# Start-up of the hybrid layer: order and queues of the first loads, size of the first weight pieces, PE warm-up

A Trainium2 kernel in Tile, reviewed for correctness before it was run.

## The reference

~~~python
import math
import jax, jax.numpy as jnp
from jax import lax
import numpy as np
D_MODEL = 2048
BATCH = 1
SEQ = 512
DEPTH = 1
N_META = 16
ATTN_WIDTH = D_MODEL // 2
CONV_WIDTH = D_MODEL - ATTN_WIDTH
HEAD_DIM = 128
N_ATTN_HEADS = ATTN_WIDTH // HEAD_DIM
CONV_K = 3
D_FF = -(-(8 * D_MODEL) // (3 * 256)) * 256
Q_BLOCK = 128
IN_COLS = 3 * ATTN_WIDTH + 3 * CONV_WIDTH
EPS = 1e-6
kernel_name = "hymba_stickbreak_shortconv_swiglu"
def _rmsnorm(x, g):
    xf = x.astype(jnp.float32)
    y = xf * lax.rsqrt(jnp.mean(xf * xf, axis=-1, keepdims=True) + EPS)
    return (y * g.astype(jnp.float32)).astype(x.dtype)
def _stick_breaking_block(q_blk, k_ctx, v_ctx, q_start):
    nq = q_blk.shape[1]
    nk = k_ctx.shape[1]
    z = jnp.einsum('bqhd,bkhd->bhqk', q_blk.astype(jnp.float32),
                   k_ctx.astype(jnp.float32)) / math.sqrt(HEAD_DIM)
    qpos = q_start + jnp.arange(nq)
    kpos = jnp.arange(nk)
    causal = kpos[None, :] < qpos[:, None]
    log_beta = jax.nn.log_sigmoid(z)
    log_keep = jnp.where(causal, jax.nn.log_sigmoid(-z), 0.0)
    log_pass = lax.cumsum(log_keep, axis=3, reverse=True) - log_keep
    w = jnp.where(causal, jnp.exp(log_beta + log_pass), 0.0)
    o = jnp.einsum('bhqk,bkhd->bqhd', w, v_ctx.astype(jnp.float32))
    return o.astype(q_blk.dtype)
def _stick_breaking_attention(q, k, v):
    bounds = [(0, N_META)] + [(N_META + i * Q_BLOCK, N_META + (i + 1) * Q_BLOCK)
                              for i in range(SEQ // Q_BLOCK)]
    outs = [_stick_breaking_block(q[:, s:e], k[:, :e], v[:, :e], s) for s, e in bounds]
    return jnp.concatenate(outs, axis=1)
def _causal_dwconv(u, w):
    rhs = w[:, None, :].astype(u.dtype)
    return lax.conv_general_dilated(
        u, rhs, window_strides=(1,), padding=[(CONV_K - 1, 0)],
        dimension_numbers=('NWC', 'WIO', 'NWC'), feature_group_count=u.shape[-1])
def setup_inputs(seed: int = 0) -> dict:
    key = jax.random.key(seed)
    ks = jax.random.split(key, 16)
    f32 = jnp.float32
    def gain(k, shape):
        return 1.0 + 0.02 * jax.random.normal(k, shape, f32)
    return {
        "x": jax.random.normal(ks[0], (BATCH, SEQ, D_MODEL), f32),
        "meta_tokens": jax.random.normal(ks[1], (N_META, D_MODEL), f32),
        "g_mix": gain(ks[2], (DEPTH, D_MODEL)),
        "w_in": jax.random.normal(ks[3], (DEPTH, D_MODEL, IN_COLS), f32) * D_MODEL ** -0.5,
        "g_q": gain(ks[4], (DEPTH, HEAD_DIM)),
        "g_k": gain(ks[5], (DEPTH, HEAD_DIM)),
        "conv_w": jax.random.normal(ks[6], (DEPTH, CONV_K, CONV_WIDTH), f32) * CONV_K ** -0.5,
        "g_attn_out": gain(ks[7], (DEPTH, ATTN_WIDTH)),
        "g_conv_out": gain(ks[8], (DEPTH, CONV_WIDTH)),
        "w_out": jax.random.normal(ks[9], (DEPTH, D_MODEL, D_MODEL), f32) * D_MODEL ** -0.5,
        "g_ffn": gain(ks[10], (DEPTH, D_MODEL)),
        "w_gate": jax.random.normal(ks[11], (DEPTH, D_MODEL, D_FF), f32) * D_MODEL ** -0.5,
        "w_up": jax.random.normal(ks[12], (DEPTH, D_MODEL, D_FF), f32) * D_MODEL ** -0.5,
        "w_down": jax.random.normal(ks[13], (DEPTH, D_FF, D_MODEL), f32) * D_FF ** -0.5,
    }
def reference(x, meta_tokens, g_mix, w_in, g_q, g_k, conv_w, g_attn_out, g_conv_out,
              w_out, g_ffn, w_gate, w_up, w_down):
    b = x.shape[0]
    meta = jnp.broadcast_to(meta_tokens.astype(x.dtype)[None], (b, N_META, D_MODEL))
    h = jnp.concatenate([meta, x], axis=1)
    L = h.shape[1]
    for l in range(DEPTH):
        n = _rmsnorm(h, g_mix[l])
        p = n @ w_in[l]
        q, k, v, gb, gc, u = jnp.split(
            p, np.cumsum([ATTN_WIDTH, ATTN_WIDTH, ATTN_WIDTH, CONV_WIDTH, CONV_WIDTH]), axis=-1)
        q = _rmsnorm(q.reshape(b, L, N_ATTN_HEADS, HEAD_DIM), g_q[l])
        k = _rmsnorm(k.reshape(b, L, N_ATTN_HEADS, HEAD_DIM), g_k[l])
        v = v.reshape(b, L, N_ATTN_HEADS, HEAD_DIM)
        o_attn = _stick_breaking_attention(q, k, v).reshape(b, L, ATTN_WIDTH)
        o_conv = gb * _causal_dwconv(gc * u, conv_w[l])
        o = jnp.concatenate([_rmsnorm(o_attn, g_attn_out[l]),
                             _rmsnorm(o_conv, g_conv_out[l])], axis=-1)
        h = h + o @ w_out[l]
        n2 = _rmsnorm(h, g_ffn[l])
        h = h + (jax.nn.silu(n2 @ w_gate[l]) * (n2 @ w_up[l])) @ w_down[l]
    return h[:, N_META:]
_drawn_inputs = setup_inputs
def setup_inputs(seed=0):
    import zlib
    import numpy as np
    out = dict(_drawn_inputs(seed))
    spreads = {}
    factors = {'g_q': 8.0, 'g_k': 8.0, 'g_attn_out': 5.297, 'g_conv_out': 5.618, 'g_ffn': 5.113}
    for name, (base, spread) in spreads.items():
        noise = np.random.default_rng([zlib.crc32(name.encode()), seed]).standard_normal(out[name].shape)
        drawn = base * np.exp(spread * noise) if base else spread * noise
        out[name] = __import__('jax').numpy.asarray(drawn.astype(out[name].dtype))
    for name, factor in factors.items():
        out[name] = (out[name] * factor).astype(out[name].dtype)
    return out
~~~

## The kernel before

This version gave wrong values:

~~~text
output 0 (1, 512, 2048): relative error 3.043e-01 (under 2e-2 is asked for); farthest at (0, 376, 1664): 19.89850425720215 for -19.28524398803711
~~~

Parts that the change does not touch are left out, as marked.

~~~python
import math
from contextlib import ExitStack, nullcontext
import concourse.bass as bass
import concourse.tile as tile
from concourse import mybir
from concourse.masks import make_identity
from concourse._compat import with_exitstack
F32 = mybir.dt.float32
F32R = mybir.dt.float32r
AF = mybir.ActivationFunctionType
ALU = mybir.AluOpType
PSUM = bass.MemoryType.PSUM
P = 128
D = 2048
SEQ = 512
META = 16
L = META + SEQ
HEADS = 8
FF = 5632
KT = D // P
FT = FF // P
CHUNKS = (4, 6, 6, 6)
T2 = SEQ // 2
EPS = 1e-6
Q0 = [0, 112, 240, 368, 496]
@with_exitstack
def hybrid_layer(ctx: ExitStack, tc: tile.TileContext, xT, w_in, w_out, w_gu, w_down, vecs, out):
    nc = tc.nc
    ve, sc, gp, pe = nc.vector, nc.scalar, nc.gpsimd, nc.tensor
    def open_pool(name, bufs=1, **kw):
        return tc.alloc_tile_pool(name=name, bufs=bufs, reuse_waits="tile", **kw)
    keep = ctx.enter_context(tc.tile_pool(name="keep", bufs=1))
    hpool = open_pool("hpool", side="right")
    sw = open_pool("sw", side="right")
    npool = open_pool("npool", side="right")
    rpool = open_pool("rpool", side="right")
    const = open_pool("const", side="right")
    tmp = open_pool("tmp", side="right")
    pp = open_pool("pp", 2, space=PSUM)
    sm = open_pool("sm", 4, space=PSUM)
    n_tmp = [0]
    def t512(cols=SEQ, tag="t", bufs=6):
        n_tmp[0] += 1
        return tmp.tile([P, cols], F32, tag=tag, bufs=bufs, name=f"tmp{n_tmp[0]}")
    def small(name):
        return sm.tile([P, 512], F32, tag="sm", name=name)
    vec = keep.tile([P, 75], F32, name="vec")
    nc.scalar.dma_start(vec, vecs)
    sc.preload_act_table_set("natural_log_exp_and_others")
    g_mix, g_ffn = vec[:, 0:16], vec[:, 16:32]
    g_att, g_cnv = vec[:, 32:40], vec[:, 40:48]
    g_q, g_k = vec[:, 48:49], vec[:, 49:50]
    cw = vec[:, 50:74]
    ones = const.tile([P, P], F32, name="ones")
    ve.memset(ones, 1.0)
    one = const.tile([P, 1], F32, name="one")
    ve.memset(one, 1.0)
    warm = small("warm")
    for i in range(10):
        pe.matmul(warm[:, :P], ones, ones, start=True, stop=True)
    ident = const.tile([P, P], F32, name="ident")
    make_identity(nc, ident)
    later = const.tile([P, P], F32, name="later")
    gp.affine_select(
        out=later, in_=ones, pattern=[[-1, P]], compare_op=ALU.is_gt, fill=0.0, base=0,
        channel_multiplier=1,
    )
    carry = const.tile([P, P], F32R, name="carry")
    ve.tensor_copy(carry, later)
    ve.tensor_copy(carry[0:1, :], ones[0:1, :])
    ones_r = keep.tile([P, P], F32R, name="ones_r")
    ve.tensor_copy(ones_r, ones)
    later_r = const.tile([P, P], F32R, name="later_r")
    ve.tensor_copy(later_r, later)
    gq_s = const.tile([P, 1], F32, name="gq_s")
    ve.tensor_scalar(gq_s, g_q, 1.0 / math.sqrt(P), None, ALU.mult)
    acc_h = hpool.tile([P, SEQ], F32, name="acc_h")
    hpool.tile([P, 24], F32, name="pad_h")
    sw_in = sw.tile([P, 6 * 8 * P], F32, name="sw_in")
    sw_split = sw.tile([P, 6 * 8 * P], F32R, name="sw_split")
    def w_place(t, n, i):
        return t[:, i * n * P : (i + 1) * n * P]
    FIRST = ((0, 4), (4, 8), (8, 12), (12, 16))
    CB = 2
    OUT_TILES = [k + 8 * half for k in range(8) for half in (1, 0)]
    groups_w = [
        [w_in[c, b] for c in (*(c + j for j in range(1, HEADS) for c in (8, 0, 16)), 32, 40, *range(24, 24 + CB)) for b in range(2)],
        [w_out[OUT_TILES[2 * i + t], b] for i in range(KT // 2) for t, b in (((0, 0), (1, 0), (0, 1), (1, 1)) if not i else ((0, 0), (0, 1), (1, 0), (1, 1)))],
    ]
    pairs = []
    for j in range(1, HEADS):
        pairs.append((8, [w_in[c + j, b] for b in range(2) for c in (32, 40)]))
        if j >= CB and j % 2:
            pairs.append((8, [w_in[c, b] for b in range(2) for c in (23 + j, 24 + j)]))
    CONV = len(pairs)
    def gate_up(f):
        return 8, [w_gu[n, f, k] for k in range(2) for n in range(2)]
    def two_down(j, n):
        return 2 * n, [
            w_down[4 * j + m : 4 * j + m + 3 : 2, k, :, : n * P].rearrange("t p c -> p t c") for k in range(2) for m in range(2)
        ]
    for f in range(FT):
        pairs.append(gate_up(f))
    k0 = CHUNKS[0]
    for j in range(KT // 4):
        pairs.append(two_down(j, k0))
    for n in CHUNKS[1:]:
        for j in range(KT // 2):
            pairs.append((n, [w_down[2 * j + m, k][:, k0 * P : (k0 + n) * P] for k in range(2) for m in range(2)]))
        k0 += n
    QUADS = ("11", "12", "22", "21")
    SIX = CONV + FT + KT // 4
    pieces = [("first", a, b) for a, b in FIRST for _ in range(3)]
    n_first = len(pieces)
    pieces += [("wide", 0, i) for i in range(len(groups_w[0]))]
    pieces += [("pair", i, s) for i in range(CONV) for s in range(7)]
    pieces += [("wide", 1, i) for i in range(len(groups_w[1]))]
    pieces += [("pair", i, s) for i in range(CONV, len(pairs)) for s in range(7)]
    quads, sums, split_w, used, wide, raws = {}, {}, [], [0], {}, []
    S_AHEAD = 2
    READ_FIRST = (*range(CONV + 9, CONV + 13), *range(CONV + FT, SIX))
    latest, opened, cast, put_off, behind = [None], [None], [None], [], []
    def load_first(i):
        _, a, b = pieces[i]
        at = w_place(sw_in, 8, 4 - i % 3 * 2 + a // 8)
        raws.append(at[:, a % 8 * P : (a % 8 + b - a) * P])
        src = w_in[(8, 0, 16)[i % 3], a // 8][:, a % 8 * P : (a % 8 + b - a) * P]
        tc.keep_in_program_order(nc.sync.dma_start(raws[i], src))
    def quad_place(i, q):
        m = QUADS.index(q)
        return w_place(sw_in, pairs[i][0], m if i < SIX else (4 * (i - SIX) + m) % 6)
    def load_quad(i, q):
        if i < len(pairs):
            n, srcs = pairs[i]
            quads[i, q] = quad_place(i, q)
            src, dst = srcs[("11", "12", "21", "22").index(q)], quads[i, q]
            if len(src.shape) == 3:
                dst = dst.rearrange("p (t c) -> p t c", t=2)
            nc.sync.dma_start(dst, src)
    def load_wide(g, i):
        if i < len(groups_w[g]):
            wide[g, i] = w_place(sw_in, 8, i % 4)
            return nc.sync.dma_start(wide[g, i], groups_w[g][i])
        load_quad((0, CONV)[g], QUADS[i % 4])
    def load_next(i, q):
        m = QUADS.index(q)
        if i == CONV - 1:
            load_wide(1, m)
        elif i < SIX:
            load_quad(i + 1, q)
            if i + 1 == SIX and m == 3:
                load_quad(SIX + 1, QUADS[0])
        else:
            load_quad(i + 1 + (m + 2) // 4, QUADS[(m + 2) % 4])
    def split_quad(src, n, half=None, later=False):
        if half is None:
            at = (len(split_w) + 2) % (S_AHEAD + 1) * 16 * P
            hi, lo = (sw_split[:, at + i * n * P : at + (i + 1) * n * P] for i in range(2))
        else:
            at = half * 8 * P
            hi, lo = (sw_split[:, at + i * 4 * P : at + (i * 4 + n) * P] for i in range(2))
        cast[0] = sc.copy(hi, src)
        def low():
            latest[0] = ve.tensor_tensor(lo, src, hi.bitcast(F32), ALU.subtract)
        if not later:
            low()
        split_w.append((hi, lo))
        return low
    def add_quads(i, name, a, b):
        n = pairs[i][0]
        sums[name] = w_place(sw_in, n, (4 if n == 8 else 6) + ((name == "t3") ^ i % 2))
        return ve.tensor_tensor(sums[name], a, b, ALU.add)
    def add_t3(i, b):
        t3 = add_quads(i, "t3", b["12"], b["22"])
        if i == CONV + 1:
            tc.keep_in_program_order(t3)
        load_next(i, "12")
    def add_last(i, b):
        ve.tensor_tensor(sums["t2"], sums["t2"], b["21"], ALU.add)
        load_next(i, "21")
    FIRST_ORDER = (5, 0, 1, 2, 3, 4, 6)
    def read_first(i):
        return tc.issue_after(opened[0].ins) if i in READ_FIRST else nullcontext()
    def prepare():
        kind, i, s = pieces[len(split_w)]
        with tc.high_priority():
            if kind == "first":
                at = len(split_w)
                split_quad(raws[at], s - i, at % 6)
                if at % 3 == 2 and s in (8, KT):
                    for n in (s // 8 - 1, s // 8 + 1):
                        tc.keep_in_program_order(load_wide(0, n))
                return
            if kind == "wide":
# ... lines 195 to 204 left out
            if s == 0:
# ... lines 206 to 219 left out
                load_next(i, "11")
            elif s == 1:
                with read_first(i - 1):
                    split_quad(sums["t1"], n)
                    sums["t2"] = sums["t1"]
                    latest[0] = ve.tensor_tensor(sums["t2"], sums["t2"], b["22"], ALU.add)
                    if not swapped:
                        add_t3(i, b)
            elif s == 2:
                split_quad(sums["t2"], n)
                if swapped:
                    with tc.issue_after(latest[0].ins):
                        add_t3(i, b)
            elif s == 3:
                with tc.issue_after(cast[0].ins) if i == CONV + 1 else nullcontext():
                    split_quad(b["22"], n)
                load_next(i, "22")
            elif s == 4:
                split_quad(sums["t3"], n)
            elif s == 5:
                split_quad(b["21"], n)
                if not swapped:
                    add_last(i, b)
            else:
# ... lines 244 to 249 left out
    def next_w():
        ahead = max(min(n_first, used[0] + 6), used[0] + 1 + S_AHEAD)
        if used[0] < n_first:
            ahead = min(ahead, n_first + 1)
        while len(split_w) < min(len(pieces), ahead):
            if n_first < len(split_w) <= n_first + S_AHEAD:
                with tc.issue_after(read_q0[3].ins):
                    prepare()
# ... lines 258 to 271 left out
    def product_steps(parts, acts, n):
        k, last = 0, n - 1
        while k <= last:
            hi, lo = next_w()
            ws = [(hi[:, a : a + P], lo[:, a : a + P]) for a in range(0, hi.shape[-1], P)]
            for n_part, (ps, a, b) in enumerate(parts):
                for i, (wh, wl) in enumerate(ws):
                    ah, al = acts[k + i]
                    pe.matmul(ps, wh, ah[:, a:b], start=k + i == 0, stop=False)
                    for w, x in ((wl, ah), (wh, al)) if used[0] <= n_first else ((wh, al), (wl, ah)):
                        pe.matmul(ps, w, x[:, a:b], start=False, stop=k + i == last and x is (al if used[0] <= n_first else ah))
                    if (n_part * len(ws) + i + 1) % len(parts) == 0:
                        tick()
            k += len(ws)
            yield
    def product(parts, acts):
        for _ in product_steps(parts, acts, len(acts)):
            pass
    def split(hi, lo, src, eng=ve):
        return sc.copy(hi, src), eng.tensor_tensor(lo, src, hi.bitcast(F32), ALU.subtract)
    def rsqrt(dst, v, n, y=None, t=None, eng=ve, times=None):
        y = t512(n, "r", 3) if y is None else y
        t = t512(n, "r", 3) if t is None else t
        sc.activation(y[:, :n], v, AF.Ln)
        sc.activation(y[:, :n], y[:, :n], AF.Exp, scale=-0.5)
        last = sc.activation(t[:, :n], y[:, :n], AF.Square)
        if times is not None:
            eng.tensor_tensor(y[:, :n], y[:, :n], times, ALU.mult)
        eng.scalar_tensor_tensor(t[:, :n], t[:, :n], -0.5, v, ALU.mult, ALU.mult)
        return last, eng.scalar_tensor_tensor(dst, t[:, :n], 1.5, y[:, :n], ALU.add, ALU.mult)
    def square_sum(acc, src, first, s=None, eng=gp):
        if first:
            sc.activation(acc, src, AF.Square)
        else:
            s = t512(src.shape[-1], "r", 3)[:, : src.shape[-1]] if s is None else s
            sc.activation(s, src, AF.Square)
            eng.tensor_tensor(acc, acc, s, ALU.add)
    dram = ctx.enter_context(tc.tile_pool(name="dram", bufs=1, space=bass.MemoryType.DRAM))
    accp = open_pool("accp")
    xpool = open_pool("xpool", KT, side="right")
    H = L // 2
    n_tiles = [npool.tile([P, 2, L + 48], F32R, name=f"n{k}")[:, :, 40:] for k in range(KT)]
    n_parts = [[t[:, part] for part in range(2)] for t in n_tiles]
    npool.tile([P, 52], F32, name="pad_n")
    n_hl = []
    accs = [rpool.tile([P, L], F32, name=f"acc_x{i}") for i in range(2)]
    acc = accs[0]
    ms, r, eps_r2, r2 = accs[1], rpool.tile([P, L], F32, name="r"), accs[1], acc
    def x_scale():
        ve.tensor_tensor(acc, acc, accs[1], ALU.add)
        for a in (0, H):
            ps = small(f"ssx{a}")
            pe.matmul(ps[:, :H], ones, acc[:, a : a + H], start=True, stop=True)
            ve.tensor_scalar(ms[:, a : a + H], ps[:, :H], 1.0 / D, EPS, ALU.mult, ALU.add)
        rsqrt(r, ms, L)
        gp.tensor_scalar(eps_r2, ms, EPS, 0.0, ALU.mult, ALU.add)
        gp.tensor_tensor(r2, r, r, ALU.mult)
    xts = []
    def load_x(k):
        xts.append(xpool.tile([P, L], F32, tag="xt", name=f"xt{k}"))
        nc.sync.dma_start(xts[k], xT[k])
    def split_x(k):
        nh, nl = (t[:, :L] for t in n_parts[k])
        g = g_mix[:, k : k + 1]
        sc.activation(nh, xts[k], AF.Copy, scale=g)
        ve.scalar_tensor_tensor(nl, xts[k], g, nh.bitcast(F32), ALU.mult, ALU.subtract)
        n_hl.append((nh, nl))
    def square_x(k):
        if k < 2:
            sc.activation(accs[k], xts[k], AF.Square)
        else:
            s = t512(L, "r", 3)
            sc.activation(s, xts[k], AF.Square)
            ve.tensor_tensor(accs[k % 2], accs[k % 2], s, ALU.add)
    def flat(ps):
        return ps.rearrange("p a b -> p (a b)")[:, T2 : T2 + L]
    def parts_of_all(ps):
        return [(ps[:, 0, T2:], 0, T2), (ps[:, 1, : L - T2], T2, L)]
    def two(t):
        return t.rearrange("p (a b) -> p a b", a=2)
    def read_qk(ps, g, cols):
        raw = t512(L, "e", 2)[:, :cols]
        s = t512(L, "e2", 2)[:, :cols]
        sc.activation(s, ps, AF.Square)
        last = sc.activation(raw, ps, AF.Copy, scale=g)
        return raw, s, cols, last
    pk0 = pp.tile([P, 2, 512], F32, tag="pp", name="pk0")
    pq0 = small("pq0")
    pv0 = pp.tile([P, 2, 512], F32, tag="pp", name="pv0")
    steps = [
        product_steps(parts_of_all(pk0), n_hl, KT),
        product_steps([(pq0, META, L)], n_hl, KT),
        product_steps(parts_of_all(pv0), n_hl, KT),
    ]
    for a, b in FIRST:
        if not a:
            load_x(0)
        for i in range(3):
            load_first(len(raws))
            if i == 1 and not a:
                load_x(1)
        for k in range(a or 2, b):
            load_x(k)
    for a, b in FIRST:
        for k in range(a, b):
            split_x(k)
        for step in steps:
            next(step)
    read_k0, read_q0 = read_qk(flat(pk0), g_k, L), read_qk(pq0, gq_s, SEQ)
    for k in range(12):
        square_x(k)
    with tc.issue_after(read_k0[3].ins):
        for k in range(12, KT):
            square_x(k)
    after(1, x_scale)
    xpool.release()
    apool = open_pool("apool", side="right")
    kns = [apool.tile([P, 640], F32, name=f"kn{i}") for i in range(1)]
    for t in kns:
        gp.memset(t[:, L:640], 0.0)
    apool.tile([P, 1344], F32, tag="sp", name="first_sp")
    accp.tile([P, 48], F32, name="pad_acc")
    acc_c = accp.tile([P, SEQ], F32, name="acc_c")
    acc_a = accp.tile([P, SEQ], F32, name="acc_a")
    N = T2 + 2
    C0 = META - 2
    mpool = open_pool("mpool")
    def host(m, name):
        return mpool.tile([P, 8 * N + (48 if m == 0 else 0)], F32R, tag=f"m{m}", name=name)
    hosts = [host(m, f"host{m}") for m in range(2)]
    lent = {}
    for t, row in zip(hosts, ((("kh", 384), ("kl", 384), ("sh", L), ("sl", L)), (("qh", SEQ), ("ql", SEQ), ("bh", 288), ("bl", 288)))):
        at = 0
        for tag, n in row:
            lent[tag] = t[:, at : at + n]
            at += n
    stpool = open_pool("stpool")
    mix_dram = [dram.tile([P, 4, 4, 2 * N], F32R, name=f"mix_dram{m}") for m in range(2)]
    MIX_AT = (1, 2, 0, 3)
    xpool2 = open_pool("xpool2")
    oa_dram = [dram.tile([P, 2, SEQ], F32R, name=f"oa_dram{h}") for h in range(HEADS)]
    def stage(name):
        return stpool.tile([P, 4 * N], F32R, tag="st_o", bufs=2, name=name)
    xs = {}
    def load_mix(k):
        xs[k] = xpool2.tile([P, 4, N], F32, tag="x", name=f"x_mix{k}")
        for m in range(4):
            at = C0 + m % 2 * T2
            tc.keep_in_program_order(nc.sync.dma_start(xs[k][:, m], xT[k + m // 2 * 8][:, at : at + N]))
    def mix_x(k):
        x = xs[k]
        for i in range(2):
            sc.activation(x[:, 2 * i : 2 * i + 2], x[:, 2 * i : 2 * i + 2], AF.Copy, scale=g_mix[:, k + 8 * i : k + 8 * i + 1])
        a0, a1, b0, b1 = (x[:, m] for m in range(4))
        ve.tensor_tensor(b1, b1, a1, ALU.subtract)
# ... lines 427 to 433 left out
    def qk_norm(read, dst, parts_of, name, at=("sh", "sl")):
# ... lines 435 to 439 left out
        def finish():
# ... lines 441 to 448 left out
            t = stpool.tile([P, 4 * N], F32, tag="st_o", bufs=2, name="t0") if name == "q0" else None
# ... lines 450 to 464 left out
    SEG = [(0, 512), (512, 912), (912, 1344)]
    def head(h):
        if h:
            pk = pp.tile([P, 2, 512], F32, tag="pp", name=f"pk{h}")
# ... lines 469 to 474 left out
        if h:
            load_mix(h - 1)
            pq = pp.tile([P, 2, 512], F32, tag="pp", name=f"pq{h}")
# ... lines 478 to 482 left out
        if h:
            pv = pp.tile([P, 2, 512], F32, tag="pp", name=f"pv{h}")
            product(parts_of_all(pv), n_hl)
        vts = []
        def scale_v():
            vts.append(t512(L, "e", 2) if h else stpool.tile([P, 4 * N], F32, tag="st_o", bufs=2, name="v0"))
# ... lines 489 to 499 left out
    def turned(h, vt):
# ... lines 501 to 504 left out
        vh = apool.tile([P, 384], F32R, tag="vh", name=f"vh{h}")
        vl = apool.tile([P, 384], F32R, tag="vl", name=f"vl{h}")
        v32 = apool.tile([P, 256], F32, tag="v32", name=f"v32{h}")
        with nullcontext() if h else tc.issue_after(split_q0[1].ins):
            split(vh, vl, ta[:, :384])
            ve.tensor_copy(v32[:16, P:], tb[:16, :P])
            last = ve.tensor_copy(v32[:, :P], ta[:, 384:512])
        if not h:
            behind[0] = last
        return vh, vl, v32
    def attend(h, kn, kh, kl, qn, qh, ql, v):
# ... lines 516 to 527 left out
        lw = apool.tile([P, 1344], F32, tag="lw", name=f"lw{h}")
        sp = apool.tile([P, 1344], F32, tag="sp", name=f"sp{h}")
        lb = apool.tile([P, 1344], F32, tag="lb", name=f"lb{h}")
# ... lines 531 to 539 left out
        for s in (2, 1, 0):
            a, b = SEG[s]
            z = zs[s][:, : b - a]
            sc.activation(lw[:, a:b], z, AF.Abs)
            sc.activation(lw[:, a:b], lw[:, a:b], AF.Exp, scale=-1.0)
            sc.activation(lw[:, a:b], lw[:, a:b], AF.Ln, bias=one[:, 0:1])
            ve.scalar_tensor_tensor(sp[:, a:b], z, 0.0, lw[:, a:b], ALU.max, ALU.add)
            ve.scalar_tensor_tensor(lb[:, a:b], z, 0.0, lw[:, a:b], ALU.min, ALU.subtract)
            causal(sp, s)
            th = apool.tile([P, b - a], F32R, tag=f"th{s}", name=f"sph{h}_{s}")
            tl = apool.tile([P, b - a], F32R, tag=f"tl{s}", name=f"spl{h}_{s}")
# ... lines 551 to 562 left out
        def sums(s):
# ... lines 564 to 580 left out
            ve.tensor_tensor(lb[:, a:b], lb[:, a:b], c[:, : b - a], ALU.subtract)
            sc.activation(lw[:, a:b], lb[:, a:b], AF.Exp)
            causal(lw, s)
            n = (512, 400, 272)[s]
            th = apool.tile([P, b - a], F32R, tag=f"th{s}", name=f"wh{h}_{s}")
            tl = apool.tile([P, b - a], F32R, tag=f"tl{s}", name=f"wl{h}_{s}")
            th, tl, w = th[:, :n], tl[:, :n], lw[:, a : a + n]
            ws[s] = (th, tl)
            if s == 2 and not h:
                sc.copy(th, w)
                after(7, lambda: ve.tensor_tensor(tl, w, th.bitcast(F32), ALU.subtract))
            else:
# ... lines 593 to 595 left out
        def mix(ws):
# ... lines 597 to 606 left out
            st = stage(f"st_o{h}")[:, : 2 * SEQ].rearrange("p (a b) -> p a b", a=2)
            hi = sc.activation(st[:, 0], o, AF.Copy, scale=g)
            lo = ve.scalar_tensor_tensor(st[:, 1], o, g, st[:, 0].bitcast(F32), ALU.mult, ALU.subtract)
            square_sum(acc_a, o, h == 0, eng=ve)
# ... lines 611 to 617 left out
    def token_scale(acc, dst, count, name, work, eng=ve, in_order=False, later=False):
        sh, sl = work[:2]
        with tc.high_priority(1 << 20 if in_order else 0):
# ... lines 621 to 623 left out
            if in_order:
                tc.keep_in_program_order(first_sum)
            pe.matmul(ps, ones_r, sl, start=False, stop=True)
        def rest(v, y, t):
# ... lines 628 to 630 left out
    def cu_product(name):
        ps = pp.tile([P, 2, 512], F32, tag="pp", name=name)
        product([(ps[:, t, :N], C0 + t * T2, C0 + t * T2 + N) for t in range(2)], n_hl)
        return ps
    def conv3(y, cu, j):
        sc.activation(y, cu[:, :SEQ], AF.Copy, scale=cw[:, 3 * j : 3 * j + 1])
        for t in (1, 2):
            ve.scalar_tensor_tensor(y, cu[:, t : t + SEQ], cw[:, 3 * j + t : 3 * j + t + 1], y, ALU.mult, ALU.add)
    def gated(p, j, y, gb, s):
        ve.tensor_tensor(p, y, gb, ALU.mult)
        square_sum(acc_c, p, j == 0, s, ve)
        sc.activation(p, p, AF.Copy, scale=g_cnv[:, j : j + 1])
    load_mix(7)
    after(19, lambda: mix_x(7))
# ... lines 645 to 656 left out
    ve.tensor_tensor(gb0, pb, r[:, META:], ALU.mult)
    assert not waiting
    def mixed_view(t):
        return t[:, : 8 * N].rearrange("p (k a n) -> p k a n", k=4, a=2)
# ... lines 661 to 671 left out
    ocpool.tile([P, 48], F32, name="pad_oc")
    def oc_slot(i, dt, name):
        return ocpool.tile([P, SEQ], dt, tag=f"oc{i}", name=name)
    OC_ORDER = (0, 1, 2, 3, 4, 5, 7, 6)
# ... lines 676 to 680 left out
    mixed += [[mixp.tile([P, 4, 2, N], F32R, name=f"mixed{i}_{m}") for m in range(2)] for i in (2, 3)]
    for i in (1, 2):
        for m in range(2):
            load = load_mixed(mixed[i][m], i, m)
            if i > 1 or m:
                tc.keep_in_program_order(load)
    ctmp = open_pool("ctmp", side="right")
    def raw_block(kh, th, a=0, n=N):
# ... lines 689 to 702 left out
    CN = SEQ + 2
    gb1 = oc_slot(7, F32, "gb1")
    pb = pp.tile([P, 2, 512], F32, tag="pp", name="pb1")
# ... lines 706 to 711 left out
    for k in range(8):
        tc.keep_in_program_order(gp.dma_start(n_tiles[k][:, :, C0 + N : C0 + 2 * N], mix_dram[k // 4][:, MIX_AT[3], k % 4].rearrange("p (a n) -> p a n", a=2)))
    sides_c = ctmp.tile([P, 3, N], F32, name="sides_c")
    def wide_product(parts, acts):
# ... lines 716 to 724 left out
    def block_product(ps, act, start):
# ... lines 726 to 730 left out
        for j in range(m):
            p, skip = ps[:, j * cols : (j + 1) * cols], m > 1 or not start
            for k in range(n):
                kk = slice((j * n + k) * P, (j * n + k + 1) * P)
                ah, al = act(0, k), act(1, k)
                opening = pe.matmul(p, hi[:, kk], ah, start=start and j == k == 0, stop=False, skip_group_check=skip)
                if j == k == 0:
                    tc.keep_in_program_order(opening)
                pe.matmul(p, hi[:, kk], al, start=False, stop=False, skip_group_check=skip)
                pe.matmul(p, lo[:, kk], ah, start=False, stop=k == n - 1, skip_group_check=skip)
# ... lines 741 to 745 left out
    def pair_product(acts, cols, out2, side, fifth=None, hook=None):
        i = pieces[used[0]][1]
        def bank(name):
            return xyz.tile([P, 512], F32, tag=name, name=f"{name}{i}")[:, :cols]
        def read_out(dst, src):
            with tc.high_priority(1 << 20 if i in (CONV, CONV + 1) else 0):
                side_read[0] = sc.copy(dst, src)
        y, z, x = bank("y"), bank("z"), bank("x")
        p1, p5, u2 = side
# ... lines 755 to 779 left out
        if fifth:
            fifth()
        if not first:
            block_product(y, acts[5], True)
        return y, lambda: (block_product(x, acts[6], False), x)[1]
    def conv_pair(j, fifth=None):
        u = ctmp.tile([P, CN], F32, tag="cu", bufs=2, name=f"cu{j}")
# ... lines 787 to 793 left out
        ocf[j] = ctmp.tile([P, SEQ], F32, tag="work0", name="y6") if j == 6 else oc_slot(min(j, 6), F32, f"y{j}")
        conv3(ocf[j], u, j)
    def gate_pair(j):
        b1 = ctmp.tile([P, CN], F32, tag="cu", bufs=2, name=f"b{j}")[:, :SEQ]
        b0 = ctmp.tile([P, CN], F32, name=f"b{j - 1}", tag="b0")[:, :SEQ]
# ... lines 799 to 808 left out
    def scale_a():
        w = [ctmp.tile([P, SEQ], F32R, tag=f"work{i}", name=f"acc_{i}") for i in (1, 2)]
        waiting_a.append(token_scale(acc_a, acc_a, 1024, "a", w, ve, True, True))
    def scale_a_rest():
        waiting_a.pop()(*(ctmp.tile([P, SEQ], F32, tag=f"work{i}", name=f"work_a{i}") for i in range(3)))
    for j in range(1, HEADS):
        conv_pair(j, scale_a if j == 1 else None)
        if j == 1:
            gated(ocf[1], 1, ocf[1], gb1, gb1)
        elif j == 2:
            scale_a_rest()
        elif j % 2:
            gate_pair(j)
    def pad(pool, n):
        pool.tile([P, n // 4], F32, name=f"pad_{pool.name}")
# ... lines 824 to 829 left out
    oa_last = oapool.tile([P, 4, 2, SEQ], F32R, name="oa_last")
# ... lines 831 to 834 left out
    oc_hi = oapool.tile([P, HEADS, SEQ], F32R, name="oc_hi")
# ... lines 836 to 846 left out
    def slots(pool, dt, m, n, name, tail=60, **kw):
        c = 2 * m * n * T2
        t = pool.tile([P, 4 + c + tail], dt, name=name, **kw)
# ... lines 850 to 857 left out
    fx = {i: dram.tile([P, 2, 8, T2], F32R, name=f"fx{i}") for i in (4, 6)}
    def wide_tmp(tag, dt=F32, bufs=1):
        n_tmp[0] += 1
        return hbuf.tile([P, SEQ], dt, tag=tag, bufs=bufs, name=f"w{n_tmp[0]}")
# ... lines 862 to 869 left out
    def out_tile():
        i = len(ps_out)
        ps_out.append([[(xyz.tile([P, 512], F32, tag=t, name=f"po{i}{t}"), 0, SEQ)] for t in ("x", "z")])
        if i == KT - 1:
            z, y = ps_out[i][1][0][0], xyz.tile([P, 512], F32, tag="y", name=f"po{i}y")
# ... lines 875 to 881 left out
    for i, j in enumerate(OUT_TILES):
# ... lines 883 to 888 left out
        if i == KT - 2:
# ... lines 890 to 894 left out
            sides = fp.tile([P, 3 * T2], F32, name="sides")
# ... lines 896 to 915 left out
        if half == 1:
            src = hbuf.tile([P, 6, T2], F32, tag="src", name=f"src{k}")
        def residual(eng):
            ve.tensor_tensor(t1, ps[0][0][0], acc_a, ALU.mult)
            eng.tensor_tensor(hj, hj, t1, ALU.add)
            for o, a, b in ps[1]:
                ve.tensor_tensor(t2[:, a:b], o, acc_c[:, a:b], ALU.mult)
                eng.tensor_tensor(hj[:, a:b], hj[:, a:b], t2[:, a:b], ALU.add)
                blks = src[:, 2 * half + a // T2 : 2 * half + b // T2]
                sc.activation(blks, hj[:, a:b].rearrange("p (a t) -> p a t", t=T2), AF.Copy, scale=g_ffn[:, j : j + 1])
                if a:
                    late_block()
        def split_f(s, i):
            split(acts[s][:, 0, k], acts[s][:, 1, k], src[:, i])
        def late_block():
            ve.tensor_tensor(src[:, 4], src[:, 3], src[:, 1], ALU.subtract)
            split_f(1, 4)
        def third_block():
            ve.scalar_tensor_tensor(src[:, 4], src[:, 4], -1.0, src[:, 0], ALU.mult, ALU.subtract)
            split_f(2, 4)
        def fourth_block():
            ve.scalar_tensor_tensor(src[:, 5], src[:, 4], -1.0, src[:, 2], ALU.mult, ALU.subtract)
            if i < KT - 1:
                ve.tensor_tensor(src[:, 1], src[:, 0], src[:, 1], ALU.subtract)
            split_f(3, 5)
        def fifth_block():
            ve.tensor_tensor(src[:, 1], src[:, 0], src[:, 1], ALU.subtract)
            split_f(4, 1)
            square_sum(acc_h, hj, False, wide_tmp("h", bufs=2), ve)
# ... lines 945 to 952 left out
        else:
# ... lines 954 to 961 left out
            st = two(wide_tmp("st", F32R, 2))
            split(st[:, 0], st[:, 1], src[:, 3 if half else 1])
            gp.dma_start(fx[6 if half else 4][:, :, k], st)
            if i == KT - 2:
                with tc.high_priority(1 << 20):
                    load_f(6, 8)
        if i < KT - 1:
            square_sum(acc_h, hj, i == 0, t1)
        (gp if i < KT - 1 else nc.sync).dma_start(out[j], hj)
    assert not waiting
    acts = [acts[s] for s in range(7)]
    def ffn_pair(acts, c1, c2, fifth=None, hook=None):
        cols = c1.shape[-1]
        side = [sides[:, n * T2 : n * T2 + cols] if cols == T2 or not n else c2[:, 2 - n] for n in range(3)]
        views = [lambda part, k, t=t: t[:, part, k] for t in acts]
        y, last = pair_product(views, cols, [c2[:, t] for t in range(2)], side, fifth, hook)
# ... lines 978 to 980 left out
    def h_scale():
        w = apool.tile([P, 5, SEQ], F32R, tag="s5", name="work_r")
        a, b = apool.tile([P, 2, SEQ], F32, tag="odd", name="work_a"), apool.tile([P, SEQ], F32, tag="even", name="work_b")
# ... lines 984 to 986 left out
    def h_scale_rest():
        with tc.issue_after(opened[0].ins):
            last, _ = waiting_h.pop()()
        with tc.issue_after(last.ins):
            sc.preload_act_table_set("silu_and_others")
    r_h = two(acc_h)
    fd = [[dram.tile([P, 2, n, T2], F32R, name=f"fd{c}_{s}") for s in range(7)] for c, n in enumerate(CHUNKS)]
    at = [(c, k) for c, n in enumerate(CHUNKS) for k in range(n)]
    def store_acts(blks, n, slots, kp):
        t = apool.tile([P, 2, n, T2], F32R, tag=f"s{n}", name=f"s{kp}_{n}")
        split(t[:, 0], t[:, 1], blks)
        c, k = at[kp]
        for i, s in enumerate(slots):
            if kp < FT // 2 - 1:
                gp.dma_start(fd[c][s][:, :, k], t[:, :, i])
            else:
                nc.sync.dma_start(fd[c][s][:, :, k].bitcast(F32), t[:, :, i].bitcast(F32))
    even = [None]
    open_gates = []
    AT_ONCE = 3 * CHUNKS[0]
    stores = []
    def gate(f, g1, u1, store_later=False):
        if f < 2 * CHUNKS[0]:
            ve.tensor_tensor(u1, u1, r_h, ALU.mult)
        ve.tensor_tensor(g1, g1, r_h, ALU.mult)
        sc.activation(g1, g1, AF.Silu)
        if f % 2 == 0:
            even[0] = even_f = apool.tile([P, 3, T2], F32, tag="even", name=f"even{f}")
# ... lines 1015 to 1017 left out
        else:
            even_f = even[0]
            odd = apool.tile([P, 5, T2], F32, tag="odd", name=f"odd{f}")
# ... lines 1021 to 1029 left out
    def load_acts(c, s):
        if c < len(CHUNKS):
            n = CHUNKS[c]
            if c:
                rings[c, s] = ring_place()[:, :, :n]
            elif s:
                rings[c, s] = slot(first, F32R, n, f"first{s}", f"first{s}")
            else:
# ... lines 1038 to 1040 left out
    for f in range(FT):
        g1 = gu_pool.tile([P, 2, T2], F32, tag="c1", name=f"g{f}")
        u1 = gu_pool.tile([P, 2, T2], F32, tag="c2", name=f"u{f}")
        def hook(n):
            if n == max(AT_ONCE - f, 1) and open_gates:
                with tc.issue_after(latest[0].ins):
                    gate(*open_gates.pop(0), True)
            if n == 3 and stores:
                with tc.issue_after(side_read[0].ins):
                    store_acts(*stores.pop())
        x = ffn_pair(acts, g1, u1, (h_scale, h_scale_rest)[f] if f < 2 else None, hook if f > AT_ONCE - 4 else None)
        sc.copy(g1[:, 1], x)
        open_gates.append((f, g1, u1))
        if f <= AT_ONCE - 4:
            if f:
                with tc.issue_after(opened[0].ins):
                    gate(*open_gates.pop(0))
        elif f >= AT_ONCE and f < FT - 1:
            gate(*open_gates.pop(0))
        if f == 2 * CHUNKS[0] + 1:
# ... lines 1061 to 1066 left out
    d_first = first.tile([P, 4, SEQ], F32, name="d_first")
# ... lines 1068 to 1073 left out
    d = cpool.tile([P, 4, SEQ], F32, name="d")
# ... lines 1075 to 1081 left out
    def down(c1, c2, acts, j, so_far):
        x = ffn_pair(acts, c1, c2)
        ve.tensor_tensor(c2, c2, r_h, ALU.mult)
        if so_far:
            ve.tensor_tensor(c2, c2, so_far[1], ALU.add)
            nc.sync.dma_start(two(out[2 * j + 1]), c2)
        else:
            add_down(2 * j + 1, c2)
        for k, src in enumerate((c1[:, 0], x)):
            ve.tensor_tensor(c1[:, k], src, r_h[:, k], ALU.mult)
            if so_far:
                ve.tensor_tensor(c1[:, k], c1[:, k], so_far[0][:, k], ALU.add)
                nc.sync.dma_start(two(out[2 * j])[:, k], c1[:, k])
        if not so_far:
            add_down(2 * j, c1)
    for j in range(KT // 4):
# ... lines 1098 to 1101 left out
        if j == KT // 4 - 1:
# ... lines 1103 to 1107 left out
            load_acts(1, 6)
        sc.copy(c1[:, 1], x)
        for m, c in ((1, c2), (0, c1)):
            for n in range(2):
                add_down(4 * j + 2 * n + m, part(c, n))
    for c in range(1, len(CHUNKS)):
        for j in range(KT // 2):
            if 1 <= j <= 5:
                load_acts(c + 1, j - 1)
            c1, c2 = (two(d[:, j % 2 * 2 + m]) for m in range(2))
            so_far = None
            if c == len(CHUNKS) - 1 and j == KT // 2 - 1:
                hh = slots(rings_p[1], F32, 1, 6, "hh", tag="ring4")[0]
                so_far = [hh[:, :, n] for n in range(2)]
# ... lines 1122 to 1137 left out
def kernel(**inputs):
# ... lines 1139 to 1151 left out
    arrays = {
# ... lines 1153 to 1156 left out
        "w_down": np.ascontiguousarray(down).reshape(KT, 2, P, FT // 2 * P),
        "vecs": np.ascontiguousarray(
            np.concatenate(
                [
# ... lines 1161 to 1174 left out
    args = [nc.dram_tensor(n, v.shape, mybir.dt.from_np(v.dtype), kind="ExternalInput").ap() for n, v in arrays.items()]
    out = nc.dram_tensor("out_T", (KT, P, SEQ), F32, kind="ExternalOutput").ap()
# ... lines 1177 to 1182 left out
~~~

## The change

The change lets the first matmuls of head 0 start sooner. The first K, Q and V weight pieces are cut to two k-tiles each (`FIRST` gains `(0, 2), (2, 4)`). The first weight piece goes out on the scalar queue ahead of the small `vec` load and the activation-table preload, while `x` starts on the sync queue. With data arriving earlier, the PE warm-up shrinks from ten matmuls to seven.

~~~diff
--- before.py
+++ after.py
@@ -44,10 +44,8 @@
         return tmp.tile([P, cols], F32, tag=tag, bufs=bufs, name=f"tmp{n_tmp[0]}")
     def small(name):
         return sm.tile([P, 512], F32, tag="sm", name=name)
     vec = keep.tile([P, 75], F32, name="vec")
-    nc.scalar.dma_start(vec, vecs)
-    sc.preload_act_table_set("natural_log_exp_and_others")
     g_mix, g_ffn = vec[:, 0:16], vec[:, 16:32]
     g_att, g_cnv = vec[:, 32:40], vec[:, 40:48]
     g_q, g_k = vec[:, 48:49], vec[:, 49:50]
     cw = vec[:, 50:74]
@@ -55,9 +53,9 @@
     ve.memset(ones, 1.0)
     one = const.tile([P, 1], F32, name="one")
     ve.memset(one, 1.0)
     warm = small("warm")
-    for i in range(10):
+    for i in range(7):
         pe.matmul(warm[:, :P], ones, ones, start=True, stop=True)
     ident = const.tile([P, P], F32, name="ident")
     make_identity(nc, ident)
     later = const.tile([P, P], F32, name="later")
@@ -79,9 +77,9 @@
     sw_in = sw.tile([P, 6 * 8 * P], F32, name="sw_in")
     sw_split = sw.tile([P, 6 * 8 * P], F32R, name="sw_split")
     def w_place(t, n, i):
         return t[:, i * n * P : (i + 1) * n * P]
-    FIRST = ((0, 4), (4, 8), (8, 12), (12, 16))
+    FIRST = ((0, 2), (2, 4), (4, 8), (8, 12), (12, 16))
     CB = 2
     OUT_TILES = [k + 8 * half for k in range(8) for half in (1, 0)]
     groups_w = [
         [w_in[c, b] for c in (*(c + j for j in range(1, HEADS) for c in (8, 0, 16)), 32, 40, *range(24, 24 + CB)) for b in range(2)],
@@ -124,9 +122,9 @@
         _, a, b = pieces[i]
         at = w_place(sw_in, 8, 4 - i % 3 * 2 + a // 8)
         raws.append(at[:, a % 8 * P : (a % 8 + b - a) * P])
         src = w_in[(8, 0, 16)[i % 3], a // 8][:, a % 8 * P : (a % 8 + b - a) * P]
-        tc.keep_in_program_order(nc.sync.dma_start(raws[i], src))
+        tc.keep_in_program_order((nc.sync if i else nc.scalar).dma_start(raws[i], src))
     def quad_place(i, q):
         m = QUADS.index(q)
         return w_place(sw_in, pairs[i][0], m if i < SIX else (4 * (i - SIX) + m) % 6)
     def load_quad(i, q):
@@ -367,9 +365,12 @@
         if not a:
             load_x(0)
         for i in range(3):
             load_first(len(raws))
-            if i == 1 and not a:
+            if len(raws) == 1:
+                tc.keep_in_program_order(nc.scalar.dma_start(vec, vecs))
+                sc.preload_act_table_set("natural_log_exp_and_others")
+            elif len(raws) == 2:
                 load_x(1)
         for k in range(a or 2, b):
             load_x(k)
     for a, b in FIRST:
~~~

## The check

The check is the build for the chip, then a run in the instruction-level simulator with its race detector on. The run must end, and the outputs must be finite and agree with the reference within bounds. The ways it can end:

A. it passes
B. a data race: two accesses to the same memory (SBUF, PSUM or DRAM) that nothing orders, a PSUM bank conflict among them
C. a semaphore race: a wait that different increments can meet, or an increment or clear that is not ordered with a wait and can change what the wait sees
D. deadlock or hang: instructions wait on each other for ever, whether the build finds the cycle, the simulator stops, or the run times out
E. NaN or inf turns up in an output or on the way
F. wrong values: finite, but they differ from the reference by more than the check allows
G. a read of memory that was never written or still holds another tile's data, or an access out of bounds
H. the build refuses the kernel: no space, an operand or instruction that the hardware rules do not allow, or a check of the builder such as low-precision accumulation
I. the chip stops the program with an error

## The review, before the run

**1. `vec`: writer and readers (least trusted).** The old code issued `nc.scalar.dma_start(vec, vecs)` right after `vec = keep.tile(...)`. The new code issues it inside the loading loop, under `if len(raws) == 1:`, some 300 lines later. The readers must now be re-checked.

- `split_x` reads `g_mix` after the loading loop. Safe.
- `read_qk(flat(pk0), g_k, L)` also comes after it. Safe.
- `conv3`, `gated` and the FFN blocks read `cw`, `g_cnv` and `g_ffn` much later. Safe.
- `ve.tensor_scalar(gq_s, g_q, 1.0 / math.sqrt(P), None, ALU.mult)` stands just before `acc_h = hpool.tile(...)`, and `g_q` is `vec[:, 48:49]`. No hunk touches it. The hunk starting at old line 79 begins at `sw_in`, three lines below that old line 76 statement, so it keeps its place.

This read is therefore traced before any write of `vec`. Dependencies follow trace order, so no read-after-write edge makes the VectorE op wait for the DMA. The only edge is write-after-read, which makes the DMA wait for the op. `keep_in_program_order` on the DMA cannot move it ahead of an earlier reader.

A tile also gets its slot at its first write, and here a read comes first. Either the builder objects to a tile without contents, or the simulator reads never-written bytes, which hold NaN. If it ran on, `gq_s` would be NaN in all 128 partitions. `read_qk(pq0, gq_s, SEQ)` would pass it to Q of head 0 as the activation scale, and so to the scores and the output.

**2. `sw_split` slots for the first pieces.** There are now 15 first pieces, in halves `at % 6` of 8·P columns. Pieces 12, 13 and 14 take halves 0, 1 and 2. The first wide piece, 15, goes to `(15 + 2) % 3 = 2`, which is halves 4 and 5, last held by pieces 10 and 11.

In `next_w`, piece 15 is prepared at `used = 13`, since max(15, 16) = 16. Pieces 10 and 11 have been multiplied by then. At `used = 15`, piece 16 takes halves 0–1 (pieces 12, 13) and piece 17 takes halves 2–3 (pieces 14, 9). All are consumed.

With 12 pieces, the old code prepared piece 12 at `used = 10`, into halves 4 and 5, over pieces 10 and 11 that were not yet multiplied. That spoils Q and V of head 0 and fits an error near 0.3. The new count cures that.

**3. `sw_in` raw places.** The `a % 8` offsets are 0, 2, 4, 0, 4 with widths 2, 2, 4, 4, 4. No piece crosses a block of eight. The wide loads fire at `s == 8` (piece 8) and `s == 16` (piece 14). They overwrite places 0 and 2, then 1 and 3, after the splits that read those places are traced. Safe.

**4. Two-tile pieces.** `hi` takes 2·P columns and `lo` starts 4·P later. `product_steps` counts tiles from `hi.shape[-1]`, so `k` runs 0, 2, 4, 8, 12, 16. Start fires only at tile 0 and stop at tile 15. Safe.

**5. Loop bookkeeping.** `load_x(0)` comes first and `load_x(1)` at `len(raws) == 2`. `range(a or 2, b)` is empty for `(0, 2)`, then covers 2 to 15. Each x tile is loaded once. `vec` is loaded once.

**6. Queues and order.** Piece 0 and `vec` use the scalar queue, the rest sync. Data edges give the semaphores; neither queue needs the other for order. The late DMA waits for an op that itself waits for no DMA, so there is no plain cycle, unless slot allocation makes one at build.

**7. PSUM and tables.** Seven warm-up matmuls into `warm` are still start/stop pairs and change no value. No activation is traced before the moved preload. Safe.

The diagnosis is a read before any write; whether it is reported as that or as NaN is less sure.

Chances: A 4%, B 1%, C 1%, D 6%, E 18%, F 3%, G 60%, H 6%, I 1%.
Forecast: G.

## The result

The version read memory that it had not written, or went out of bounds.

~~~text
RuntimeError: Attempt to read data for sbuf tensor vec_82 (id: 6) accessed memory that's uninitialized
~~~

## The repair

A later version passed the same check. Against the failing version:

~~~diff
--- before.py
+++ after.py
@@ -65,19 +65,18 @@
     )
     carry = const.tile([P, P], F32R, name="carry")
     ve.tensor_copy(carry, later)
     ve.tensor_copy(carry[0:1, :], ones[0:1, :])
     ones_r = keep.tile([P, P], F32R, name="ones_r")
     ve.tensor_copy(ones_r, ones)
     later_r = const.tile([P, P], F32R, name="later_r")
     ve.tensor_copy(later_r, later)
     gq_s = const.tile([P, 1], F32, name="gq_s")
-    ve.tensor_scalar(gq_s, g_q, 1.0 / math.sqrt(P), None, ALU.mult)
     acc_h = hpool.tile([P, SEQ], F32, name="acc_h")
     hpool.tile([P, 24], F32, name="pad_h")
     sw_in = sw.tile([P, 6 * 8 * P], F32, name="sw_in")
     sw_split = sw.tile([P, 6 * 8 * P], F32R, name="sw_split")
     def w_place(t, n, i):
         return t[:, i * n * P : (i + 1) * n * P]
     FIRST = ((0, 2), (2, 4), (4, 8), (8, 12), (12, 16))
     CB = 2
     OUT_TILES = [k + 8 * half for k in range(8) for half in (1, 0)]
@@ -367,18 +366,19 @@
         for i in range(3):
             load_first(len(raws))
             if len(raws) == 1:
                 tc.keep_in_program_order(nc.scalar.dma_start(vec, vecs))
                 sc.preload_act_table_set("natural_log_exp_and_others")
             elif len(raws) == 2:
                 load_x(1)
         for k in range(a or 2, b):
             load_x(k)
+    ve.tensor_scalar(gq_s, g_q, 1.0 / math.sqrt(P), None, ALU.mult)
     for a, b in FIRST:
         for k in range(a, b):
             split_x(k)
         for step in steps:
             next(step)
     read_k0, read_q0 = read_qk(flat(pk0), g_k, L), read_qk(pq0, gq_s, SEQ)
     for k in range(12):
         square_x(k)
     with tc.issue_after(read_k0[3].ins):
~~~

## Which parts matter

Each of these was run through the same check:

- only the part of the repair at lines 74 to 74 (from `ve.tensor_scalar(gq_s, g_q, 1.0 / math.sqrt(P), None, ALU.mult)`) of the failing version: was refused by the build ("  line 1177, in kernel: with tile.TileContext(nc) as tc:")
- only the part of the repair at lines 376 to 376 (from `for a, b in FIRST:`) of the failing version: read memory that it had not written, or went out of bounds, as before

## Why

**The fault.** The change moves the only write of `vec` in the printed code and leaves one of its readers behind. Before, `nc.scalar.dma_start(vec, vecs)` stood right after `vec = keep.tile([P, 75], F32, name="vec")`. After the change the load is `tc.keep_in_program_order(nc.scalar.dma_start(vec, vecs))`, inside the loop that loads the first pieces and under `if len(raws) == 1:`.

The constant set-up still contains, at line 74, `ve.tensor_scalar(gq_s, g_q, 1.0 / math.sqrt(P), None, ALU.mult)`. Here `g_q` is `vec[:, 48:49]`, a view of the same tile. In the order in which the code is traced, this instruction reads column 48 of `vec` about 300 lines before anything writes it.

**How the message comes about.** Dependencies are taken from the accesses already traced. When the VectorE instruction is traced, `vec` has no writer, so no read-after-write edge makes it wait for the DMA. The DMA comes later as a writer after a reader, and that edge can only hold the DMA back behind the read. The VectorE instruction therefore runs on bytes that nobody has written. The simulator stops there and names the tile: `Attempt to read data for sbuf tensor vec_82 (id: 6) accessed memory that's uninitialized`. The build let this pass.

**The repair.** It moves one statement. Line 74 goes away, and the same `ve.tensor_scalar` is traced after the loading loop, just before the loop that calls `split_x`. By then the DMA into `vec` has been traced, so the scale waits for it. The reader of `gq_s` shown in the printed code, `read_qk(pq0, gq_s, SEQ)`, still comes later and receives a defined value. This cures the fault: it restores the missing order and hides nothing.

**The runs of the parts.** Each half of the move was run alone.

- With only line 74 removed, the build refused the kernel. `gq_s` is then read without any write in the shown code. That is the likely reason, but the printed tool text gives only a source line and no reason.
- With only the late statement added, the run failed as before. The early read was still there, and a correct later write of `gq_s` does not help a check that stops at the first bad read.

So both halves are needed. The early read is the fault, and the late statement supplies the value that its removal takes away.

**What the repair leaves in place.** The passing version keeps the new `FIRST`, the seven warm-up matmuls, the first weight piece on the scalar queue, and the late places of the `vec` load and the table preload. None of them had to be undone.

**What is not settled.** The earlier version gave wrong values, with a relative error of 3.043e-01, and the repaired version passes. The move of `gq_s` cannot explain that difference, because the earlier version loaded `vec` before the scale. Something in the rest of this change must have removed the wrong values. The count of first pieces (12 before, 15 now) against the slots of `sw_split` is a plausible cause, but no run above isolates it (not run).

## On a chip

By the code it would do harm on a chip too: nothing makes the scale wait for the load, so `gq_s` would be made from whatever SBUF held, and at least head 0's Q would be scaled by it with no error raised by the missing order. This rests on the code and on the dependency rule; what SBUF holds at that moment, and a run on a chip, are not shown.

## The review in hindsight

The review named the fault and the letter. The deciding step was to list readers of `vec` after its load had moved and to place each listed one before or after the new load. That found `gq_s`, whose operand is the alias `g_q` and not the name `vec`. It also used the hunk boundaries to show that the statement keeps its old place although the diff does not print it.

It then drew the right consequence: the dependency runs the wrong way, and `keep_in_program_order` on the DMA cannot move it ahead of a reader traced earlier. It left open whether the builder would object, the read would be refused, or NaN would spread; the run shows the refused read.

One statement goes further than the evidence. "The new count cures that", about the `sw_split` slots, is an arithmetic argument. The later pass agrees with it, but no run tests it alone.

## What to carry to other kernels

When a load is moved later in the code, list every reader of its tile, views with other names included, and check that each is still traced after the load. Dependencies follow the order of tracing, so a reader left above the load is not made to wait for it, and pinning the load in program order does not help. Look in unchanged lines as well: here the faulty line was not in the diff. Move the early reader itself, and check that the readers of what it writes still come after it; a second, correct computation further down leaves the bad read in place.
